# A change to a kernel

A Trainium2 kernel in raw Bass. Each change is traced through the code before it is run; then its result is given, and at the end why.

## The inputs

From the reference program:

~~~python
D_MODEL = 1024
BATCH = 1
SEQ = 256
DEPTH = 2
N_MEM = 256
POOL_WINDOWS = (2, 4, 8, 16)
N_POOL_GROUPS = 4
POOL_WIDTH = D_MODEL // 2
POOL_GROUP = POOL_WIDTH // N_POOL_GROUPS
CONV_WIDTH = D_MODEL // 2
CONV_K = 3
N_XHEADS = 4
XHEAD_DIM = D_MODEL // N_XHEADS
D_FF = 2816
N_EXPERTS = 8
TOP_K = 2
D_FF_EXPERT = 3584
EPS = 1e-6
N_DENSE = (DEPTH + 1) // 2
N_MOE = DEPTH // 2
IN_WIDTH = POOL_WIDTH + 3 * CONV_WIDTH + 2 * D_MODEL
kernel_name = "hybrid_pool_shortconv_xattn_moe"
_drawn_inputs = setup_inputs
def setup_inputs(seed: int = 0) -> dict:
    key = jax.random.key(seed)
    ks = jax.random.split(key, 32)
    f32 = jnp.float32
    def nrm(k, shape, fan_in):
        return jax.random.normal(k, shape, f32) * (fan_in ** -0.5)
    def gain(k, shape):
        return 1.0 + 0.05 * jax.random.normal(k, shape, f32)
    return {
        "x": jax.random.normal(ks[0], (BATCH, SEQ, D_MODEL), f32),
        "mem": jax.random.normal(ks[1], (BATCH, N_MEM, D_MODEL), f32),
        "g_mix": gain(ks[2], (DEPTH, D_MODEL)),
        "w_in": nrm(ks[3], (DEPTH, D_MODEL, IN_WIDTH), D_MODEL),
        "w_pool_group": nrm(ks[4], (DEPTH, N_POOL_GROUPS, POOL_GROUP, POOL_GROUP), POOL_GROUP),
        "pool_scale": gain(ks[5], (DEPTH, POOL_WIDTH)),
        "w_pool_out": nrm(ks[6], (DEPTH, POOL_WIDTH, D_MODEL), POOL_WIDTH),
        "conv_w": nrm(ks[7], (DEPTH, CONV_K, CONV_WIDTH), CONV_K),
        "w_conv_out": nrm(ks[8], (DEPTH, CONV_WIDTH, D_MODEL), CONV_WIDTH),
        "w_mix_out": nrm(ks[9], (DEPTH, D_MODEL, D_MODEL), D_MODEL),
        "g_xattn": gain(ks[10], (DEPTH, D_MODEL)),
        "g_mem": gain(ks[11], (DEPTH, D_MODEL)),
        "w_xq": nrm(ks[12], (DEPTH, D_MODEL, D_MODEL), D_MODEL),
        "w_xk": nrm(ks[13], (DEPTH, D_MODEL, D_MODEL), D_MODEL),
        "w_xv": nrm(ks[14], (DEPTH, D_MODEL, D_MODEL), D_MODEL),
        "w_xo": nrm(ks[15], (DEPTH, D_MODEL, D_MODEL), D_MODEL),
        "g_ffn": gain(ks[16], (DEPTH, D_MODEL)),
        "w_ff_gate": nrm(ks[17], (N_DENSE, D_MODEL, D_FF), D_MODEL),
        "w_ff_up": nrm(ks[18], (N_DENSE, D_MODEL, D_FF), D_MODEL),
        "w_ff_down": nrm(ks[19], (N_DENSE, D_FF, D_MODEL), D_FF),
        "w_router": nrm(ks[20], (N_MOE, D_MODEL, N_EXPERTS), D_MODEL),
        "w_e_gate": nrm(ks[21], (N_MOE, N_EXPERTS, D_MODEL, D_FF_EXPERT), D_MODEL),
        "w_e_up": nrm(ks[22], (N_MOE, N_EXPERTS, D_MODEL, D_FF_EXPERT), D_MODEL),
        "w_e_down": nrm(ks[23], (N_MOE, N_EXPERTS, D_FF_EXPERT, D_MODEL), D_FF_EXPERT),
        "g_final": gain(ks[24], (D_MODEL,)),
    }
def setup_inputs(seed=0):
    import zlib
    import numpy as np
    out = dict(_drawn_inputs(seed))
    spreads = {}
    factors = {'g_xattn': 3.273, 'g_mem': 2.887}
    for name, (base, spread) in spreads.items():
        noise = np.random.default_rng([zlib.crc32(name.encode()), seed]).standard_normal(out[name].shape)
        drawn = base * np.exp(spread * noise) if base else spread * noise
        out[name] = __import__('jax').numpy.asarray(drawn.astype(out[name].dtype))
    for name, factor in factors.items():
        out[name] = (out[name] * factor).astype(out[name].dtype)
    return out
~~~

## The kernel

This version passes the check below. Parts that the changes do not touch are left out, as marked.

~~~python
import concourse.bass as bass
from concourse import mybir
F32 = mybir.dt.float32
F32R = mybir.dt.float32r
I32 = mybir.dt.int32
ALU = mybir.AluOpType
ACT = mybir.ActivationFunctionType
AX_X = mybir.AxisListType.X
P = 128
EPS = 1e-6
UNIT = 2048
RAW = 6
# ... lines 13 to 25 left out
def trunk(nc, a, out):
    SEQ, D = a["x"].shape[1:]
    DEPTH = a["w_in"].shape[0]
    NT, KD = SEQ // P, D // P
# ... lines 30 to 32 left out
    NE, DFE = a["w_e_gate"].shape[1], a["w_e_gate"].shape[3]
# ... lines 34 to 80 left out
    G_MIX, G_XATTN, G_MEM, G_FFN = (i * DEPTH * KD for i in range(4))
    R_CONV = 4 * DEPTH * KD
    R_SCALE = R_CONV + DEPTH * CK * NG
    ROWS = R_SCALE + DEPTH * NG
# ... lines 85 to 87 left out
    place_of = {}
    def place(name, shape, dt, where=None):
        size = 4
        for s in shape[1:]:
            size *= s
        if where is None:
            where = at["top"]
            at["top"] += (size + 63) // 64 * 64
        place_of[name] = where
        return nc.alloc_sbuf_tensor_at(name, shape, dt, offset=where)
# ... lines 98 to 100 left out
    Mh = place("mem_hi", [P, KD, SEQ], F32R)
    Ml = place("mem_lo", [P, KD, SEQ], F32R)
# ... lines 103 to 120 left out
    cT = place("consts_t", [P, ROWS], F32)
    inv = place("inv_count", [P, NG, PAD], F32)
    wpg = place("w_group", [P, NG, P], F32)
    wrt = place("w_rout", [P, KD, NE], F32)
# ... lines 125 to 139 left out
    cg = place("c_gateT", [P, NG, SEQ], F32, sc)
    bg = place("b_gateT", [P, NG, SEQ], F32, sc + 4096)
    up = place("u_pool_pad", [P, NG, PAD + SEQ], F32, sc + 8192)
    s1 = place("win_sum1", [P, NG, PAD + SEQ], F32, sc + 12544)
    s2 = place("win_sum2", [P, NG, PAD + SEQ], F32, sc + 16896)
    pp = place("pooledT", [P, NG, SEQ], F32, sc + 21248)
    zc = place("conv_in_pad", [P, NG, CK - 1 + SEQ], F32, sc + 25344)
    qT = place("qT", [P, KD, SEQ], F32, sc)
    pr = place("probs", [P, NH, NT, SEQ], F32, sc + 8192)
    pT = place("probsT", [P, NH, NT, SEQ], F32, sc + 16384)
    Fh = place("ff_hi", [P, FT, SEQ], F32R, sc)
    Fl = place("ff_lo", [P, FT, SEQ], F32R, sc + FT * SEQ * 4)
    st2 = [place(f"ff_tmp{i}", [P, 4, SEQ], F32, sc + 22528 + 4096 * i) for i in range(2)]
    hg = place("h_tok", [P, NT, D], F32, place_of["kT"])
    m0 = moe_top
    def moe(name, shape, dt, region):
        t = place(name, shape, dt, region[0])
        n = 4
        for s in shape[1:]:
            n *= s
        region[0] += (n + 63) // 64 * 64
        assert region[0] <= region[1], name
        return t
    work = [m0, m0 + 6144]
    fixed = [m0 + 6144, m0 + 8192]
    small = [place_of["w_group"], place_of["w_group"] + 2048]
    tables = [place_of["act_tok1"], place_of["act_tok1"] + 2048]
    late = [place_of["a_hi"], place_of["a_hi"] + 8192]
    act_t = moe("act_tok", [P, SG * WIDE[0]], F32, work)
    y32 = place("y_slots", [P, D], F32, m0)
    gbc = place("g_rows", [P, D], F32, m0)
# ... lines 171 to 177 stand in the diff
    lgt = moe("logits", [P, NT, NE], F32, small)
    pos = moe("rank", [P, NT, NE], F32, small)
    gate = moe("gate", [P, NT, NE], F32, small)
    posv = moe("rank_of_visit", [P, NT, COLS], F32, small)
    gatev = moe("gate_of_visit", [P, NT, COLS], F32, small)
    above, within = [moe(f"rank_{n}", [P, NT, NE], F32, small) for n in ("above", "within")]
    first = moe("first_spilled", [P, NT, 1], F32, small)
    table = [moe(f"table{i}", [P, NE, NE], F32, tables) for i in range(3)]
    row = [moe(f"row{i}", [P, NE], F32, tables) for i in range(7)]
    e_iota = moe("expert_iota", [P, NE], F32, tables)
    rank_of = moe("rank_of_visit_no", [P, NE], F32, tables)
    by_load = moe("rank_by_load", [P, NE], F32, tables)
    eid = moe("expert_of_visit", [P, NE], I32, tables)
    nvis = moe("last_visit", [P, 1], I32, tables)
    gc = moe("gate_slot", [P, 1], F32, tables)
    first_silu = moe("first_silu", [P, 1], F32, tables)
    he = moe("h_slots", [P, KD, 2, CAP], F32, late)
# ... lines 195 to 200 stand in the diff
    yl = place("y_lo", [P, D], F32R, place_of["mem_hi"] + 4096)
    aT = [place("actT", [P, SG * WIDE[0] // P, P], F32, place_of["mem_hi"]),
          place("actT_end", [P, SG * WIDE[1] // P, P], F32, m0)]
    gfin = place("g_final_rows", [P, D], F32, ring)
# ... lines 205 to 213 left out
    def end_of(w, g):
        return max(i for i, o in enumerate(order) if o[:2] == (w, g)) + 1
# ... lines 216 to 225 left out
    def covered(i):
        other = range(TURN, BODY) if i < TURN else range(TURN)
        return max(n for n in other if span[n][0] < span[i][1])
# ... lines 229 to 235 stand in the diff
        tail_xg tail_o tail_o1 gfin_loaded stored""".split()
    import contextlib
    with contextlib.ExitStack() as ctx:
        ctx.enter_context(nc.sbuf_tensor("arena", [P, arena_size // 4], F32))
        ps = ctx.enter_context(nc.psum_tensor("ps", [P, 8, 512], F32))
# ... lines 241 to 244 left out
        tp_free = [ctx.enter_context(nc.semaphore(f"tp_free{i}")) for i in range(2)]
# ... lines 246 to 248 left out
        def tiles_of(c, n=4):
            return pair(c)[:, 0:n * SEQ].rearrange("p (d t) -> p d t", t=SEQ)
        def bank(b):
            return ps[:, b, :]
# ... lines 253 to 282 left out
        with nc.Block() as block:
            @block.sync
            def _(sp):
# ... lines 286 to 308 left out
                sp.dma_start(wrt[:], a["w_router"][0].rearrange("(k p) e -> p k e", p=P)).then_inc(s["wrt_loaded"], 16)
                for u in range(4, U0):
                    if u == q_start[0] + 4:
                        sp.wait_ge(s["merged_ready"], 2)
# ... lines 313 to 316 left out
                sp.wait_ge(s["merged_ready"], 2 * DEPTH)
# ... lines 318 to 339 left out
                def trunk_left(block):
# ... lines 341 to 344 left out
                    elif block == 7:
                        sp.wait_ge(s["scores_done"], NH * DEPTH)
                    elif block == 8:
                        sp.wait_ge(s["o_done"], NH * DEPTH)
# ... lines 349 to 377 left out
            def _(pool):
                chain = [0]
                def link(ins):
                    chain[0] += 1
                    ins.then_inc(s["pool_chain"], 1)
                    pool.wait_ge(s["pool_chain"], chain[0])
# ... lines 384 to 393 left out
                def root(n, parts):
                    pool.wait_ge(s["sumsq_ready"], parts)
# ... lines 396 to 409 left out
                pool.wait_ge(s["merged_ready"], 2 * DEPTH)
# ... lines 411 to 428 left out
                pool.wait_ge(s["hg_ready"], NT)
# ... lines 430 to 482 left out
            def _(act):
                p = At()
                def copy(dst, src, scale=1.0):
                    return act.activation(dst, src, ACT.Copy, scale=scale)
                def split_to(u):
                    while p.u <= min(u, U0 - 1):
# ... lines 489 to 493 left out
                        copy(whi[n % SPL][:, 0:size], raw[n % RAW][:, 0:size]).then_inc(s["hi_ready"], 1)
# ... lines 495 to 512 left out
                def evac_norm(dst, row, lo=0, hi=KD // 2):
                    for kk in range(lo, hi):
                        act.wait_ge(s["tp_done"], p.q + 1)
                        src = bank(6 + p.q % 2).rearrange("p (k t) -> p k t", k=2)
                        for k in range(2):
                            ins = copy(dst[:, 2 * kk + k, :], src[:, k, :], cT[:, row + 2 * kk + k:row + 2 * kk + k + 1])
                        ins.then_inc(s["hi_evac"], 1)
                        p.q += 1
# ... lines 521 to 536 left out
                copy(cT[:], bank(7)[:, 0:ROWS]).then_inc(s["consts_used"], 1)
# ... lines 538 to 546 left out
                for c in range(2):
# ... lines 548 to 550 left out
                    copy(kT[:, 4 * c:4 * c + 4, :], tiles_of(p.c)).then_inc(pair_free[p.c % 3], 1)
# ... lines 552 to 554 left out
                copy(cols(vv, 0), pair(p.c).rearrange("p (t n) -> p t n", t=NT)).then_inc(pair_free[p.c % 3], 1)
                p.c += 1
                for l in range(DEPTH):
                    ue += 2
                    chunk_in(ue)
                    copy(up[:, :, PAD:], tiles_of(p.c)).then_inc(pair_free[p.c % 3], 1)
# ... lines 561 to 563 left out
                    copy(cg[:, :, :], tiles_of(p.c)).then_inc(pair_free[p.c % 3], 1)
# ... lines 565 to 567 left out
                    copy(bg[:, :, :], tiles_of(p.c)).then_inc(pair_free[p.c % 3], 1)
                    p.c += 2
                    ue += 2
                    for i in range(4):
# ... lines 572 to 576 left out
                        if i == 1:
                            act.wait_ge(s["conv_ready"], l + 1)
                            copy(Bh[:, 4:8, :], cg[:, :, :]).then_inc(s["hi_evac"], 1)
# ... lines 580 to 588 left out
                    for c in range(2):
                        split_to(ue + 3 + c)
                        act.wait_ge(s["merged_f"], 2 * l + c + 1)
                        copy(Ah[:, 4 * c:4 * c + 4, :], gT[:, 4 * c:4 * c + 4, :]).then_inc(s["hi_evac"], 1)
# ... lines 593 to 603 left out
                    copy(cols(vv, 1), pair(p.c).rearrange("p (t n) -> p t n", t=NT)).then_inc(pair_free[p.c % 3], 1)
# ... lines 605 to 616 left out
                    def probs_t(h):
                        act.wait_ge(s["tp_done"], p.q + 1)
                        copy(pT[:, h, :, :], bank(6 + p.q % 2).rearrange("p (m t) -> p m t", m=NT)
                             ).then_inc(tp_free[p.q % 2], 1)
                        p.q += 1
                    for h in range(NH):
                        act.wait_ge(s["max_ready"], NH * l + h + 1)
                        src = bank(2 * ((p.c + h // 2) % 3) + h % 2).rearrange("p (t m) -> p t m", t=NT)
# ... lines 625 to 627 left out
                        ins.then_inc(s["exp_done"], 1)
# ... lines 629 to 631 left out
                    def o_hi(h):
                        act.wait_ge(s["o_done"], NH * l + h + 1)
                        src = bank(2 * ((p.c + h // 2) % 3) + h % 2).rearrange("p (d t) -> p d t", d=2)
                        copy(Ah[:, 2 * h:2 * h + 2, :], src).then_inc(s["hi_evac"], 1)
# ... lines 636 to 643 left out
                    if l == 0:
                        evac_norm(Mh, G_MEM + KD, 0, 2)
                        split_to(ue + 3)
                        evac_norm(Mh, G_MEM + KD, 2, 4)
# ... lines 648 to 657 stand in the diff
                        for t in range(NT):
                            if t == 0:
                                act.wait_ge(s["x_half"], x_sumsq.n)
                            else:
# ... lines 662 to 668 stand in the diff
                        for c in range(2):
                            ue += 2
                            if c:
                                norm_in(Ah, G_FFN, ue)
                            chunk_in(ue)
                            copy(kT[:, 4 * c:4 * c + 4, :], tiles_of(p.c)).then_inc(pair_free[p.c % 3], 1)
                            p.c += 1
                        for f in range(2):
                            for i, (c0, n) in enumerate(FCH):
# ... lines 678 to 686 left out
                                copy(Fh[:, 4 * i:4 * i + nf, :], st2[i % 2][:, 0:nf, :]).then_inc(s["hi_evac"], 1)
# ... lines 688 to 697 left out
                        copy(cols(vv, 0), pair(p.c).rearrange("p (t n) -> p t n", t=NT)).then_inc(pair_free[p.c % 3], 1)
                        p.c += 1
                def gathered(v, paired):
                    act.wait_ge(s["g_done"], every(v, 2, 3 + paired) if paired is not None else 1)
# ... lines 702 to 713 left out
                def y_hi(v, n_groups):
# ... lines 715 to 720 left out
                    for c, done in enumerate(("yact_done", "ydve_done")):
                        act.wait_ge(s[done], every(v, 1, 1))
                        copy(yh[0:used, c * C:(c + 1) * C], y32[0:used, c * C:(c + 1) * C], gc[0:used, 0:1]).then_inc(s["yhi_ready"], 1)
# ... lines 724 to 747 left out
                copy(h_hi[:], hg[:]).then_inc(s["h_hi_ready"], 1)
# ... lines 749 to 760 left out
            def _(dve):
                p = At()
                chain = [0]
                def link(ins):
                    chain[0] += 1
                    ins.then_inc(s["dve_chain"], 1)
                    dve.wait_ge(s["dve_chain"], chain[0])
# ... lines 768 to 775 left out
                def minus(dst, src, hi):
                    return dve.tensor_tensor(dst, src, hi.bitcast(F32), ALU.subtract)
# ... lines 778 to 780 left out
                def normalize(src, dst):
                    dve.wait_ge(s["rstd_ready"], p.n + 1)
                    for t in range(NT):
                        dve.tensor_scalar(dst[:, t, :], src[:, t, :], rstd[:, p.n, t:t + 1], None, ALU.mult
                                          ).then_inc(s["xn_ready"], 1)
                    p.n += 1
                def evac_norm(dst, hi, row, k0=0, k1=KD // 2):
                    for kk in range(k0, k1):
                        hi_wait()
                        src = bank(6 + p.q % 2).rearrange("p (k t) -> p k t", k=2)
                        for k in range(2):
                            n = 2 * kk + k
                            ins = dve.scalar_tensor_tensor(out=dst[:, n, :], in0=src[:, k, :],
                                                           scalar=cT[:, row + n:row + n + 1],
                                                           in1=hi[:, n, :].bitcast(F32), op0=ALU.mult, op1=ALU.subtract)
                        ins.then_inc(tp_free[p.q % 2], 1)
                        p.q += 1
                def norm_in(dst, hi, row, ue):
                    split_to(ue + 1)
                    evac_norm(dst, hi, row, 0, 2)
                    split_to(ue + 2)
                    evac_norm(dst, hi, row, 2, 4)
                    p.c += 1
                def x_add(ue):
# ... lines 805 to 809 left out
                    if c == 0:
                        dve.tensor_tensor(cols(x, c), cols(x, c), src, ALU.add).then_inc(pair_free[p.c % 3], 1)
                    else:
                        for t in range(NT):
                            xs = x[:, t, C:]
                            dve.tensor_tensor(xs, xs, src[:, t, :], ALU.add
                                              ).then_inc(pair_free[p.c % 3] if t else s["x_half"], 1)
                    p.c += 1
# ... lines 818 to 823 stand in the diff
                dve.wait_ge(s["consts_used"], 1)
                split_to(0)
                evac_norm(Ml, Mh, G_MEM)
# ... lines 827 to 834 left out
                for l in range(DEPTH):
# ... lines 836 to 839 left out
                    E = PAD + SEQ
                    link(dve.tensor_tensor(s1[:, :, 1:], up[:, :, 1:], up[:, :, 0:E - 1], ALU.add))
                    link(dve.tensor_tensor(s2[:, 1:, 3:], s1[:, 1:, 3:], s1[:, 1:, 1:E - 2], ALU.add))
                    ue += 2
                    split_to(ue + 2)
                    link(dve.tensor_tensor(s1[:, 2:, 7:], s2[:, 2:, 7:], s2[:, 2:, 3:E - 4], ALU.add))
                    link(dve.tensor_tensor(s2[:, 3:, PAD:], s1[:, 3:, PAD:], s1[:, 3:, PAD - 8:E - 8], ALU.add))
                    for g, w in enumerate(WINDOWS):
                        src = (s1, s2)[g % 2]
                        last = dve.scalar_tensor_tensor(out=pp[:, g, :], in0=src[:, g, PAD:], scalar=1.0 / w,
                                                        in1=up[:, g, PAD:], op0=ALU.mult, op1=ALU.subtract)
# ... lines 851 to 853 left out
                    for g in range(NG):
                        src = (s1, s2)[g % 2]
                        last = dve.tensor_tensor(pp[:, g, 0:PAD], src[:, g, PAD:2 * PAD], inv[:, g, :], ALU.mult)
# ... lines 857 to 879 left out
                    dve.tensor_tensor(cg[:], cg[:], bg[:], ALU.mult).then_inc(s["conv_ready"], 1)
# ... lines 881 to 883 left out
                    minus(Bl[:, 4:8, :], cg[:], Bh[:, 4:8, :]).then_inc(s["yc_ready"], 1)
# ... lines 885 to 896 left out
                    for c in range(4):
# ... lines 898 to 906 left out
                        if c >= 2:
                            dve.wait_ge(free(p.c - 1), u_free(p.c - 1))
                            m = gT[:, 4 * (c - 2):4 * (c - 2) + 4, :]
                            dve.tensor_tensor(m, m, g, ALU.add).then_inc(s["merged_f"], 1)
                            split_to(ue + 2)
                            hi_wait()
                            minus(Al[:, 4 * (c - 2):4 * (c - 2) + 4, :], m, Ah[:, 4 * (c - 2):4 * (c - 2) + 4, :]
                                  ).then_inc(s["merged_ready"], 1)
# ... lines 915 to 923 left out
                    for h in range(NH + 1):
                        if h < NH:
                            dve.wait_ge(s["scores_done"], NH * l + h + 1)
                            src = bank(2 * ((p.c + h // 2) % 3) + h % 2).rearrange("p (t m) -> p t m", t=NT)
                            link(dve.tensor_reduce(mx[:, l, h, :], src, AX_X, ALU.max))
                            dve.tensor_scalar(nmx[:, l, h, :], mx[:, l, h, :], -1.0, None, ALU.mult
# ... lines 930 to 933 left out
                        dve.wait_ge(s["exp_done"], NH * l + h + 1)
                        link(dve.reciprocal(rs[:, l, h, :], sm[:, l, h, :]))
                        for t in range(NT):
                            ins = dve.tensor_scalar(pr[:, h, t, :], pr[:, h, t, :], rs[:, l, h, t:t + 1], None, ALU.mult)
                            if t == 0 and h % 2:
                                ins.then_inc(pair_free[(p.c + h // 2) % 3], 1)
                        ins.then_inc(s["probs_ready"], 1)
                    p.c += 2
                    p.q += NH
                    for h in range(NH):
                        hi_wait()
                        src = bank(2 * ((p.c + h // 2) % 3) + h % 2).rearrange("p (d t) -> p d t", d=2)
                        ins = minus(Al[:, 2 * h:2 * h + 2, :], src, Ah[:, 2 * h:2 * h + 2, :])
                        ins.then_inc(pair_free[(p.c + h // 2) % 3] if h % 2 else s["o_ready"], 1)
                    p.c += 2
                    ue += 2
                    if l == 0:
# ... lines 951 to 953 left out
                        evac_norm(Ml, Mh, G_MEM + KD, 0, 2)
                        split_to(ue + 3)
                        evac_norm(Ml, Mh, G_MEM + KD, 2, 4)
                    else:
# ... lines 958 to 966 stand in the diff
                        ue += 2
                        split_to(ue + 2)
                        p.c += 1
                        ue += 2
                        norm_in(Al, Ah, G_FFN, ue)
                        for f in range(2):
                            for i, (c0, n) in enumerate(FCH):
# ... lines 974 to 982 left out
                                ins = dve.tensor_tensor(t_, t_, tiles_of(p.c, nf), ALU.mult)
                                ins.then_inc(free(p.c), 1)
                                hi_wait()
                                minus(Fl[:, 4 * i:4 * i + nf, :], t_, Fh[:, 4 * i:4 * i + nf, :]).then_inc(s["ff_ready"], 1)
# ... lines 987 to 989 left out
                                x_add(ue)
                        normalize(x, xn)
                        ue += 2
# ... lines 993 to 999 stand in the diff
                    dve.scalar_tensor_tensor(out=hg[:, t, :], in0=x[:, t, :], scalar=rstd[:, NORMS - 2, t:t + 1], in1=gbc[:],
                                             op0=ALU.mult, op1=ALU.mult).then_inc(s["hg_ready"], 1)
# ... lines 1002 to 1011 stand in the diff
                        last = dve.scalar_tensor_tensor(out=tmp[:, t, :], in0=src[:, t, :], scalar=top[:, t:t + 1],
                                                        in1=rev[:, t, :], op0=ALU.is_equal, op1=ALU.mult)
                    link(last)
                    link(dve.tensor_reduce(r[:], tmp[:], AX_X, ALU.max))
                    for t in range(NT):
                        last = dve.tensor_scalar(hot[:, t, :], rev[:, t, :], r[:, t:t + 1], None, ALU.is_equal)
                    link(last)
                first_max(lg, rc[0], rt[0], rt[1], rc[4])
# ... lines 1020 to 1026 stand in the diff
                    for t in range(NT):
                        ins = dve.tensor_scalar(S[:, t, hf, :], iota[:], ranks[:, t, n], None, ALU.is_equal)
                    ins.then_inc(s["s_ready"], 1)
                def gathered(v, paired):
                    dve.wait_ge(s["g_done"], every(v, 2, 4 + 2 * paired) if paired is not None else 2)
                    if paired is None:
                        dve.tensor_copy(he[:, 4:, 1, :], bank(4).rearrange("p (k c) -> p k c", c=P)[:, :, 0:CAP]
# ... lines 1034 to 1039 left out
                def y_lo(v, n_groups):
# ... lines 1041 to 1046 left out
                    for c in range(2):
                        cc = slice(c * C, (c + 1) * C)
                        dve.wait_ge(s["yhi_ready"], every(v, 2, c + 1))
                        dve.scalar_tensor_tensor(out=yl[0:used, cc], in0=y32[0:used, cc], scalar=gc[0:used, 0:1],
                                                 in1=yh[0:used, cc].bitcast(F32), op0=ALU.mult, op1=ALU.subtract).then_inc(s["y_ready"], 1)
                def add_piece(n, v):
# ... lines 1053 to 1055 left out
                    dve.tensor_tensor(xs, xs, bank(SCATTER_BANKS[n]), ALU.add).then_inc(s["xadd_done"], 1)
                def slot_rows(v):
                    dve.wait_ge(s["ts_done"], every(v, 1, 1))
                    dve.tensor_copy(ST[:], bank(5)[:, 0:SEQ])
                    dve.tensor_copy(gc[:], bank(5)[:, SEQ:SEQ + 1]).then_inc(s["st_ready"], 1)
                def act_rows(g, v, n_groups):
# ... lines 1062 to 1065 left out
                    dve.tensor_tensor(rows_, rows_, ps[:, 3:3 + n_groups, 0:n].rearrange("p h (c b) -> p h b c", c=P),
                                      ALU.mult).then_inc(s["act_ready"], 1)
# ... lines 1068 to 1085 left out
                    if paired or (more and not isinstance(v, int)):
                        gathered(v, 1 if paired else 0)
                dve.wait_ge(s["rank_done"], 1)
                rk = bank(0)[:, 0:NT * NE].rearrange("p (t e) -> p t e", t=NT)
# ... lines 1090 to 1095 stand in the diff
                dve.memset(ST[:].bitcast(F32), 0.0)
                dve.memset(ps[:, 6:8, :], 0.0).then_inc(s["zero_done"], 1)
                gathered(0, None)
                dve.wait_ge(s["exp2_done"], 1)
                link(dve.tensor_scalar(rc[4][:], rc[3][:], 1.0, None, ALU.add))
                link(dve.reciprocal(rc[5][:], rc[4][:]))
                link(dve.tensor_tensor(rc[6][:], rc[3][:], rc[5][:], ALU.mult))
                for t in range(NT):
                    last = dve.tensor_scalar(rt[5][:, t, :], rt[3][:, t, :], rc[6][:, t:t + 1], None, ALU.mult)
                link(last)
                for t in range(NT):
                    ins = dve.scalar_tensor_tensor(out=gate[:, t, :], in0=rt[0][:, t, :], scalar=rc[5][:, t:t + 1],
                                                   in1=rt[5][:, t, :], op0=ALU.mult, op1=ALU.add)
# ... lines 1109 to 1117 left out
            def _(pe):
# ... lines 1119 to 1123 left out
                def parts(u):
# ... lines 1125 to 1176 left out
                def take_bank():
                    if tpn[p.q % 2]:
                        pe.wait_ge(tp_free[p.q % 2], tpn[p.q % 2])
                    tpn[p.q % 2] += 1
                tpn = [0, 0]
                def transposes(src, lo, hi):
                    for kk in range(lo, hi):
# ... lines 1184 to 1191 left out
                        ins.then_inc(s["tp_done"], 1)
# ... lines 1193 to 1195 left out
                def normed(q0):
                    seen = set()
                    def ready(k):
                        q = q0 + k // 2
                        if q not in seen:
                            seen.add(q)
                            pe.wait_ge(tp_free[q % 2], q // 2 + 1)
                    return ready
                def keep_clock(n):
                    take_pair()
                    for _ in range(n):
                        pe.matmul(pair(p.c)[:, 0:P], ident[:], ident[:], start=True, stop=True)
# ... lines 1208 to 1211 left out
                pe.transpose(bank(7)[:, 0:P], rows[:], ident[:]).then_inc(s["consts_done"], 1)
# ... lines 1213 to 1224 left out
                for l in range(DEPTH):
# ... lines 1226 to 1253 left out
                    def probs_t(h):
                        pe.wait_ge(s["probs_ready"], NH * l + h + 1)
# ... lines 1256 to 1260 left out
                        ins.then_inc(s["tp_done"], 1)
# ... lines 1262 to 1279 left out
                    def head_out(h):
# ... lines 1281 to 1283 left out
                        pe.wait_ge(tp_free[q % 2], q // 2 + 1)
# ... lines 1285 to 1289 left out
                        ins.then_inc(s["o_done"], 1)
# ... lines 1291 to 1298 left out
                    def ready(k):
                        h = k // 2
                        if h not in seen:
                            seen.add(h)
# ... lines 1303 to 1305 left out
                            else:
                                pe.wait_ge(s["o_ready"], NH // 2 * l + h // 2 + 1)
                    chunk_n(2, XA, ready)
                    q_mem = p.q
                    if l == 0:
# ... lines 1311 to 1318 left out
                        for f in range(2):
# ... lines 1320 to 1323 left out
                            r = once(s["ff_ready"], lambda k: 3 * f + k // 4 + 1)
# ... lines 1325 to 1328 left out
                        transposes(xn, 2, 4)
                    else:
                        ready = normed(p.q)
# ... lines 1332 to 1337 stand in the diff
                                        landed(t)
                                    for k in range(2):
                                        n = 2 * kk + k
                                        ins = pe.transpose(b[:, k, t * P:(t + 1) * P], x[:, t, n * P:(n + 1) * P], ident[:])
                                ins.then_inc(s["tp_done"], 1)
# ... lines 1343 to 1348 left out
                            else:
                                pe.wait_ge(pair_free[(p.c - 1) % 3], u_free(p.c - 1))
                        chunk_n(2, XA, already, early=lambda: transposes_x(0, 2, first_half))
# ... lines 1352 to 1375 stand in the diff
                pe.matmul(bank(0)[:, 0:2 * NE], tri[:], both, start=True, stop=False, skip_group_check=True)
                pe.matmul(bank(0)[:, NE:2 * NE], ones[:], sel[:, 0, :], start=False, stop=True, skip_group_check=True
                          ).then_inc(s["rank_done"], 1)
# ... lines 1379 to 1391 stand in the diff
                    for k in range(KD):
                        o = bank(2 + k // 2)[:, (k % 2) * 2 * P:(k % 2 + 1) * 2 * P]
                        for m, h in enumerate((h_hi, h_lo)):
# ... lines 1395 to 1397 left out
                        if k % 4 == 3 or (paired and k % 2):
                            ins.then_inc(s["g_done"], 1)
                def unit_landed(i, v):
                    pe.wait_ge(moe_loaded[i], landed(v))
                def gate_up(i, v, n_groups):
# ... lines 1403 to 1417 left out
                    for h in range(n_groups):
                        for q in range(4):
                            ins = pe.matmul(ps[q * QP:(q + 1) * QP, b0 + h, 0:n], he[:, k, hf, h * QP:(h + 1) * QP],
                                            w[:, q * n:(q + 1) * n], start=k == 0, stop=k == KD - 1, skip_group_check=True)
# ... lines 1422 to 1428 left out
                def down(i, v, n_groups):
# ... lines 1430 to 1436 left out
                    for k in range(n):
                        for h in range(n_groups):
                            lhs = aT[g][:, h * r + b0 + k, q0 * QP:(q0 + 1) * QP]
                            for q in range(4):
                                ins = pe.matmul(o[q * QP:(q + 1) * QP, h * 256:(h + 1) * 256], lhs,
                                                w[:, k, q * 256:(q + 1) * 256],
                                                start=g == 0 and part == 0 and k == 0 and h % 2 == 0,
                                                stop=i == BODY - 1 and k == n - 1, skip_group_check=True)
                    ins.then_inc(s["unit_used"], 1)
                def scatter(v, after_groups):
# ... lines 1447 to 1449 left out
                    for n, b in enumerate(SCATTER_BANKS):
                        t, c = n // 2, n % 2
                        for m, y in enumerate((yh, yl)):
                            ins = pe.matmul(bank(b), ST[0:used, t * P:(t + 1) * P], y[0:used, c * C:(c + 1) * C],
                                            start=m == 0, stop=m == 1)
                        ins.then_inc(s["sc_done"], 1)
                def slot_t(v):
                    pe.wait_ge(s["gatev_ready"], 1)
                    for t in range(NT):
                        pe.transpose(bank(5)[:, t * P:(t + 1) * P], S[:, t, half(v), :].bitcast(F32), ident[:])
                    for t in range(NT):
                        ins = pe.matmul(bank(5)[:, SEQ:SEQ + 1], S[:, t, half(v), :].bitcast(F32),
# ... lines 1462 to 1468 stand in the diff
                def visit(v, n_groups=SG, after_groups=SG, more=True):
                    for i in range(BODY):
                        (down if order[i][0] == "down" else gate_up)(i, v, n_groups)
# ... lines 1472 to 1490 left out
        with nc.Block() as block:
            @block.scalar
            def _(act):
# ... lines 1494 to 1498 left out
                for c, done in enumerate(("tail_y32", "tail_y32d")):
# ... lines 1500 to 1510 left out
            def _(dve):
# ... lines 1512 to 1521 left out
                for n, (c, t) in enumerate(PIECES):
                    dve.wait_ge(s["tail_sc"], n + 1)
                    xs = x[:, t, c * C:(c + 1) * C]
                    dve.tensor_tensor(xs, xs, bank(n), ALU.add).then_inc(s["tail_x"], 1)
# ... lines 1526 to 1528 left out
                dve.scalar_tensor_tensor(out=hg[:, 0, :], in0=x[:, 0, :], scalar=rstd[:, 8, 0:1], in1=gfin[:],
                                         op0=ALU.mult, op1=ALU.mult).then_inc(s["tail_o"], 1)
                dve.tensor_tensor(hg[:, 1, :], x[:, 1, :], gfin[:], ALU.mult).then_inc(s["tail_xg"], 1)
# ... lines 1532 to 1575 left out
~~~

## The check

Each version is built for the chip and then run in the instruction-level simulator with its race detector on. The run must end, and the outputs must be finite and agree with the reference within bounds. A version can fail by a data race, a semaphore race, a deadlock, NaN or inf, wrong values, a read of memory that it has not written, or a refusal by the build. The simulator fills memory that was never written with NaN and refuses most reads of bytes that still belong to an earlier tile. The race detector takes semaphore waits and drains, with what follows from them, as order. Queue order serves between TensorE's matmuls and transposes, except in the row-tile case below; on another engine it does not order a compute instruction's write after an earlier compute instruction's read, whatever the distance. It also counts as data races, when nothing orders them, two engines on one PSUM bank and 32-partition quadrant, reads included; two matmuls from different row tiles of one tiling mode into one bank and quadrant; and two Pool instructions in which different Q7 cores both read or both write the same 16 partitions, the cores being counted from each operand's start partition. A wait on an engine's compute instruction covers its earlier compute instructions. Most reads of SBUF or PSUM bytes last written under another tensor's name are refused, padding included.

## Change 1, to the kernel above

~~~diff
--- before.py
+++ after.py
@@ -171,7 +171,6 @@
     iota = moe("iota_slots", [P, P], F32, fixed)
     tri = moe("strict_upper", [P, P], F32, fixed)
     ones = moe("ones", [P, P], F32, fixed)
-    wr2 = moe("w_rout_parts", [P, KD, 2 * NE], F32R, fixed)
     rev = moe("rev_index", [P, NT, NE], F32, small)
     rt = [moe(f"route{i}", [P, NT, NE], F32, small) for i in range(6)]
     rc = [moe(f"route_c{i}", [P, NT], F32, small) for i in range(9)]
@@ -195,6 +194,7 @@
     S = moe("sel_tok", [P, NT, 2, P], F32R, late)
     ST = place("sel_slot", [P, SEQ], F32R, place_of["strict_upper"])
     assert place_of["ones"] == place_of["strict_upper"] + 512
+    xT = place("x_t", [P, KD, SEQ], F32, place_of["mem_hi"])
     h_hi = place("h_hi", [P, NT, D], F32R, place_of["mem_lo"])
     h_lo = place("h_lo", [P, NT, D], F32R, place_of["kT"])
     yh = place("y_hi", [P, D], F32R, place_of["mem_hi"])
@@ -229,7 +229,7 @@
     names = """const_loaded mem_loaded mem_t1_loaded x_loaded wpg_loaded wrt_loaded gbc_loaded setup_done
         consts_done consts_used hi_ready lo_ready unit_used sumsq_ready rstd_ready xn_ready tp_done hi_evac
         pads_ready pooled_ready group_done conv_ready yc_ready merged_f merged_ready scores_done max_ready
-        exp_done probs_ready o_done o_ready ff_ready dve_chain pool_chain wrh_ready wrl_ready
+        exp_done probs_ready o_done o_ready ff_ready dve_chain pool_chain xt_ready
         x_half count_done hg_ready logits_done hot_ready gatev_ready sel_ready rank_done exp2_done visits_ready count_ready eid_ready table_ready gate_ready
         zero_done h_hi_ready h_lo_ready t_done g_done sc_done ts_done silu_ready he0_ready he1_ready yact_done ydve_done yhi_ready act_ready
         actT_ready y_ready xadd_done st_ready s_ready tail_y32 tail_y32d tail_y tail_yl tail_sc tail_x tail_ss tail_r
@@ -648,10 +648,13 @@
                     ue += 2
                     split_to(ue + 2)
                     if l == DEPTH - 1:
-                        act.wait_ge(s["wrt_loaded"], 16)
-                        act.wait_ge(s["merged_ready"], 2 * DEPTH)
-                        copy(wr2[:, :, 0:NE], wrt[:]).then_inc(s["wrh_ready"], 1)
-                        evac_norm(Mh, G_FFN + KD, 0, 2)
+                        def evac_x(lo, hi):
+                            for kk in range(lo, hi):
+                                act.wait_ge(s["tp_done"], p.q + 1)
+                                row = G_FFN + KD + 2 * kk
+                                copy(xT[:, 2 * kk, :], bank(6 + p.q % 2)[:, 0:SEQ], cT[:, row:row + 1]).then_inc(s["xt_ready"], 1)
+                                p.q += 1
+                        evac_x(0, 2)
                         act.wait_ge(pair_free[(p.c - 2) % 3], u_free(p.c - 2))
                         sumsq(x, x_junk, 0)
                         x_sumsq.n += 1
@@ -662,7 +665,7 @@
                                 act.wait_ge(pair_free[(p.c - 1) % 3], u_free(p.c - 1))
                             sumsq(x, x_junk, 1, (t,))
                         p.n += 1
-                        evac_norm(Mh, G_FFN + KD, 2, 4)
+                        evac_x(2, 4)
                     else:
                         x_sumsq()
                     if l == 0:
@@ -818,6 +821,13 @@
                 x_add.n = 0
                 def free(c):
                     return pair_free[c % 3]
+                def evac_x(lo, hi):
+                    for kk in range(lo, hi):
+                        dve.wait_ge(s["tp_done"], p.q + 1)
+                        row = G_FFN + KD + 2 * kk + 1
+                        dve.tensor_scalar(xT[:, 2 * kk + 1, :], bank(6 + p.q % 2)[:, SEQ:], cT[:, row:row + 1], None, ALU.mult
+                                          ).then_inc(tp_free[p.q % 2], 1)
+                        p.q += 1
                 dve.wait_ge(s["setup_done"], 1)
                 link(dve.reciprocal(inv[:], inv[:]))
                 normalize(xm, xm)
@@ -958,9 +968,7 @@
                         x_add(ue)
                     ue += 2
                     if l == DEPTH - 1:
-                        evac_norm(Ml, Mh, G_FFN + KD, 0, 2)
-                        dve.wait_ge(s["wrh_ready"], 1)
-                        minus(wr2[:, :, NE:], wrt[:], wr2[:, :, 0:NE]).then_inc(s["wrl_ready"], 1)
+                        evac_x(0, 2)
                     x_add(ue)
                     if l == 0:
                         normalize(x, xn)
@@ -993,7 +1001,7 @@
                         norm_in(Al, Ah, G_MIX + KD, ue)
                 for c in range(p.c - 3, p.c):
                     dve.wait_ge(free(c), u_free(c))
-                evac_norm(Ml, Mh, G_FFN + KD, 2, 4)
+                evac_x(2, 4)
                 dve.wait_ge(s["rstd_ready"], p.n + 1)
                 dve.wait_ge(s["gbc_loaded"], 16)
                 def h_rows(t):
@@ -1002,10 +1010,8 @@
                 h_rows(0)
                 dve.wait_ge(s["setup_done"], 2)
                 dve.wait_ge(s["logits_done"], 1)
-                parts = bank(3)[:, 0:2 * NT * NE].rearrange("p (t h e) -> p t h e", t=NT, h=2)
                 lg = lgt[:]
-                link(dve.tensor_copy(lg, parts[:, :, 0, :]))
-                link(dve.tensor_tensor(lg, lg, parts[:, :, 1, :], ALU.add))
+                link(dve.tensor_copy(lg, bank(3)[:, 0:NT * NE].rearrange("p (t e) -> p t e", t=NT)))
                 def first_max(src, top, hot, tmp, r):
                     link(dve.tensor_reduce(top[:], src, AX_X, ALU.max))
                     for t in range(NT):
@@ -1020,7 +1026,6 @@
                 link(dve.scalar_tensor_tensor(out=rt[2][:], in0=rt[0][:], scalar=-BIG, in1=lg, op0=ALU.mult, op1=ALU.add))
                 first_max(rt[2][:], rc[1], rt[3], rt[1], rc[5])
                 dve.tensor_tensor(rt[4][:], rt[0][:], rt[3][:], ALU.add).then_inc(s["hot_ready"], 1)
-                h_rows(1)
                 link(dve.tensor_tensor(rc[8][:], rc[1][:], rc[0][:], ALU.subtract))
                 dve.tensor_tensor(rc[2][:], rc[8][:], rstd[:, NORMS - 2, :], ALU.mult).then_inc(s["sel_ready"], 1)
                 def select(n, ranks, hf):
@@ -1090,6 +1095,7 @@
                 link(dve.scalar_tensor_tensor(out=pos[:], in0=rk, scalar=1.0, in1=rt[4][:], op0=ALU.add,
                                               op1=ALU.mult))
                 select(slice(FIRST, FIRST + 1), pos, 1)
+                h_rows(1)
                 dve.wait_ge(s["count_done"], 1)
                 dve.tensor_copy(rt[1][:], bank(1)[:, 0:NT * NE].rearrange("p (t e) -> p t e", t=NT)
                                 ).then_inc(s["count_ready"], 1)
@@ -1332,6 +1338,8 @@
                         def transposes_x(lo, hi, landed):
                             for kk in range(lo, hi):
                                 take_bank()
+                                if kk >= 2:
+                                    pe.wait_ge(s["xt_ready"], kk - 1)
                                 b = bank(6 + p.q % 2).rearrange("p (k t) -> p k t", k=2)
                                 for t in range(NT):
                                     if kk == lo:
@@ -1352,24 +1360,24 @@
                         assert p.c % 3 == 1
                 def logits(k):
                     ready(k)
-                    for n, h in enumerate((Mh, Ml)):
-                        for t in range(NT):
-                            ins = pe.matmul(bank(3)[:, 2 * t * NE:2 * (t + 1) * NE], h[:, k, t * P:(t + 1) * P], wr2[:, k, :],
-                                            start=k == 0 and n == 0 and t == 0, stop=k == KD - 1 and n == 1,
-                                            skip_group_check=True)
+                    if k % 2 == 0:
+                        pe.wait_ge(s["xt_ready"], k // 2 + 1)
+                    for t in range(NT):
+                        ins = pe.matmul(bank(3)[:, t * NE:(t + 1) * NE], xT[:, k, t * P:(t + 1) * P], wrt[:, k, :],
+                                        start=k == 0 and t == 0, stop=k == KD - 1, skip_group_check=True)
                     return ins
                 take_pair()
-                pe.wait_ge(s["wrl_ready"], 1)
+                pe.wait_ge(s["wrt_loaded"], 16)
                 for k in range(KD // 2):
                     logits(k)
                 transposes_x(2, 4, second_half)
-                keep_clock(8)
+                keep_clock(2)
                 for k in range(KD // 2, KD):
                     ins = logits(k)
                 ins.then_inc(s["logits_done"], 1)
                 for c in range(p.c - 3, p.c):
                     pe.wait_ge(pair_free[c % 3], c // 3 + 1)
-                keep_clock(20)
+                keep_clock(14)
                 pe.wait_ge(s["hot_ready"], 1)
                 sel = rt[4]
                 both = sel[:].rearrange("p t e -> p (t e)")
@@ -1379,13 +1387,14 @@
                 pe.matmul(bank(1)[:, 0:2 * NE], ones[:], both, start=True, stop=True).then_inc(s["count_done"], 1)
                 def gather_first():
                     pe.wait_ge(s["s_ready"], 1)
-                    for k in range(KD):
-                        o = bank(3 + k // 4)[:, (k % 4) * P:(k % 4 + 1) * P]
-                        for t in range(NT):
+                    for t in range(NT):
+                        pe.wait_ge(s["hg_ready"], t + 1)
+                        for k in range(KD):
+                            o = bank(3 + k // 4)[:, (k % 4) * P:(k % 4 + 1) * P]
                             ins = pe.matmul(o, hg[:, t, k * P:(k + 1) * P], S[:, t, 1, :].bitcast(F32),
-                                            start=t == 0, stop=t == NT - 1)
-                        if k % 4 == 3:
-                            ins.then_inc(s["g_done"], 1)
+                                            start=t == 0 and k % 4 == 0, stop=t == NT - 1, skip_group_check=True)
+                            if t == NT - 1 and k % 4 == 3:
+                                ins.then_inc(s["g_done"], 1)
                 def gather(n, paired):
                     pe.wait_ge(s["s_ready"], n)
                     pe.wait_ge(s["h_lo_ready"], 1)
@@ -1462,7 +1471,6 @@
                                         gatev[:, t, bass.ds(every(v, 1, 0), 1)], start=t == 0, stop=t == NT - 1)
                     ins.then_inc(s["ts_done"], 1)
                 keep_clock(4)
-                pe.wait_ge(s["hg_ready"], NT)
                 gather_first()
                 pe.wait_ge(s["zero_done"], 1)
                 pe.wait_ge(s["count_ready"], 1)
~~~

### Trace

1. Hunks in diff order.
 - `wr2` is removed from region `fixed`.
 - `xT` [P, KD, SEQ] F32 is added at `place_of["mem_hi"]`.
 - Semaphores `wrh_ready` and `wrl_ready` go; `xt_ready` comes.
 - ScalarE, last layer: the `wrt` split, two waits and `evac_norm(Mh, ...)` give way to `evac_x`, which writes even `xT` rows from the first half of bank 6 or 7.
 - The same on ScalarE for kk 2 and 3.
 - VectorE: a new `evac_x` writes odd `xT` rows from the second half of the same bank and increments `tp_free`. It replaces three uses of `evac_norm(Ml, Mh, ...)` and `minus`.
 - VectorE: the logits copy reads 16 columns of bank 3; `h_rows(1)` moves after `select`.
 - PE: `transposes_x` gains a wait on `xt_ready`.
 - PE: logits become one fp32 matmul per (k, t); `keep_clock` counts shrink.
 - PE: `gather_first` runs t outside k, with one start per bank and `hg_ready` waits inside. The later `hg_ready` wait is dropped.

2. Space and names. `xT` takes 8 × 256 × 4 = 8192 bytes per partition, exactly the size of `Mh` at that offset, so it stays clear of `mem_lo`. Rows 0, 2, 4, 6 come from ScalarE and rows 1, 3, 5, 7 from VectorE, all under the name `xT`. Removing `wr2` only frees the last 8 × 16 × 4 = 512 bytes of the 2048-byte `fixed` region. Nothing printed is allocated there after it, so no tensor moves.

3. Are the old `Mh` bytes still in use when `xT` is written? The last printed fill is `evac_norm(Mh, G_MEM + KD, ...)` at l = 0, for layer 1's memory projections. The matmuls that read it precede the transposes of `transposes_x` on PE. MATMULs complete in program order as the Trainium skill's tensor engine page states, and each `evac_x` waits on `tp_done`. VectorE's own reads of `Mh` ended with `tp_free` increments that PE's `take_bank` waited on before later transposes. Both kinds of earlier read are ordered before the new writes.

4. ScalarE `evac_x(0, 2)`, first trip, with q the first transpose number:
 `act.wait_ge(s["tp_done"], p.q + 1)`, then `copy(xT[:, 2 * kk, :], bank(6 + p.q % 2)[:, 0:SEQ], ...)`. At kk = 0 it reads columns 0 to 255 of bank 6 + q % 2 on 128 partitions, writes row 0, and increments `xt_ready` to 1. The scale is a [P, 1] operand at row G_FFN + KD + 0, as the layout requires.

5. VectorE `evac_x(0, 2)`, first trip:
 `dve.wait_ge(s["tp_done"], p.q + 1)`, then `dve.tensor_scalar(xT[:, 2 * kk + 1, :], bank(6 + p.q % 2)[:, SEQ:], ...)`. It reads columns 256 to 511 of the same bank on 128 partitions and increments `tp_free[q % 2]`. `bank(b)` is `ps[:, b, :]` over [P, 8, 512] F32, so one bank is 512 fp32 columns, 2 KiB. The two halves are one bank and all four quadrants.

6. Does anything order those two reads? In the replaced code VectorE called `hi_wait()` inside `evac_norm`, and ScalarE incremented `hi_evac` after its copies, so VectorE read the bank only after ScalarE. The new VectorE function waits on `tp_done` alone, never on `xt_ready`. The new ScalarE function likewise waits only on `tp_done`, never on `tp_free`. Both are released by the same PE increment.

7. Could an order follow indirectly for kk = 0? After the transpose of number q, ScalarE's next action is the read itself, with `xt_ready` increment after it. PE is the only printed waiter on `xt_ready`: `if kk >= 2: pe.wait_ge(s["xt_ready"], kk - 1)` and the waits in `logits`. VectorE's read at kk = 0 does not wait for any PE instruction later than `tp_done` q + 1, so no path runs ScalarE read → VectorE read. In the reverse direction, VectorE's `tp_free` increment is consumed by PE only afterwards, and ScalarE's read at kk = 0 waits on nothing after it. The pair is unordered.

8. Middle trip, kk = 1: bank 6 + (q + 1) % 2, with waits on `tp_done` at q + 2 on both sides. The same pair appears. Last trip, kk = 3: VectorE has waited first on `free(c)` for three pairs, and ScalarE has run `sumsq` in between. These fix lower bounds before the transposes are consumed, yet add no printed wait from one evacuation to the other. The kk = 0 pair already suffices.

9. Do disjoint columns excuse it? The Trainium skill's PSUM page says ScalarE reading with VectorE reading on one bank × quadrant raises `PSUM_COLLISION`, disjoint columns included, and colliding readers mostly get wrong data. The check also names two engines on one bank and quadrant, reads included. The suspicion stands as a fault.

10. Reuse of banks 6 and 7 by PE. For kk = 2, `take_bank` waits on VectorE's release of the bank and `xt_ready` ≥ 1 covers ScalarE's kk = 0 read. For kk = 3, `xt_ready` ≥ 2 covers kk = 1. VectorE's `memset(ps[:, 6:8, :], 0.0)` comes after `logits_done`, and `logits(6)` waited for `xt_ready` ≥ 4. No further race there.

11. Logits. k = 0 waits `xt_ready` 1, k = 6 waits 4; odd k relies on `ready(k)` → `tp_free`, incremented by VectorE after its row. `wrt` is fully loaded by the `wrt_loaded` ≥ 16 wait. Bank 3 receives 8 columns per t: start only at k = 0, t = 0 clears the bits, t = 1 then overwrites clear columns 8 to 15, and later k accumulate. The copy `bank(3)[:, 0:NT * NE]` matches this layout. Operands are fp32 on both sides.

12. Does the wait in `transposes_x` deadlock? For kk = 2 it needs ScalarE's kk = 0 copy, which needs only `tp_done` of the first transpose. It is already past, since `logits(0)` waited for it. No cycle.

13. `gather_first`. Banks 3 and 4 each get a start at t = 0, k = 0 or 4; k = 1 to 3 overwrite clear bits in their own columns; t = 1 accumulates. `g_done` still rises twice, at k = 3 and k = 7 of t = 1. VectorE's read of bank 3 precedes `s_ready`, which PE waits on. `h_rows(1)` follows `select` on VectorE with no printed wait on `gather_first` before it, and raises `hg_ready` to 2 before `gathered(0, None)` waits on `g_done`. No cycle.

14. Counts: ScalarE drops four `hi_evac` increments and VectorE drops four `hi_wait` calls, so those stay paired. The body of `hi_wait` is left out, but the new `evac_x` does not call it, so that gap does not affect step 7.

15. Weighing. The data layout, accumulation and counters close. The unordered ScalarE and VectorE reads of one PSUM bank at kk = 0 are certain in the ordering graph, whatever the timing, and are met before the logits. The forecast is a data race by PSUM bank conflict.

Verdict before the run: it fails with a data race (chance of passing: 4 in 100).

### Result

The version failed with a data race.

~~~text
PsumBankConflict: PSUM bank conflict (core 0): Activation READ(ps) and the earlier DVE READ(ps) both use PSUM bank 6, partitions 0-31, and nothing orders them: the earlier instruction is DVE instruction #344 and engine Activation is only synchronized with DVE instructions through #343.
Prior Instruction I-4314 : DVE TensorScalarPtr wait:S[tp_done]>=37 out=[dt.float32@x_t_153_set+256:[[2048, 128], [1, 256]]] in=[dt.float32@ps_set+3328:[[4096, 128], [1, 256]], dt.float32@consts_t_72_set+57:[[96, 128], [1, 1]]] op0=AluOpType.mult reverse0=False op1=AluOpType.bypass reverse1=False apply_transpose=False is_tensor_scalar_addr=False is_scalar_tensor_tensor=False is_tensor_tensor_scan=False negate_second_output=False  update:S[tp_free0]++1
Current Instruction I-3446 : ACT Activation wait:S[tp_done]>=37 out=[dt.float32@x_t_153_set:[[2048, 128], [1, 256]]] in=[dt.float32@ps_set+3072:[[4096, 128], [1, 256]], 0, dt.float32@consts_t_72_set+56:[[96, 128], [1, 1]], 0] func=ActivationFunctionType.Copy  update:S[xt_ready]++1
~~~

## Trying a fix

Steps 6 and 7 found it: DVE I-4314 and Activation I-3446 both wait only for `tp_done` >= 37, then read halves of PSUM bank 6. VectorE's `evac_x` must instead wait for `xt_ready`, which covers every trip and, through `tp_free`, PE's reuse.

~~~diff
--- before.py
+++ after.py
@@ -824,5 +824,5 @@
                 def evac_x(lo, hi):
                     for kk in range(lo, hi):
-                        dve.wait_ge(s["tp_done"], p.q + 1)
+                        dve.wait_ge(s["xt_ready"], kk + 1)
                         row = G_FFN + KD + 2 * kk + 1
                         dve.tensor_scalar(xT[:, 2 * kk + 1, :], bank(6 + p.q % 2)[:, SEQ:], cT[:, row:row + 1], None, ALU.mult
~~~

ScalarE raises `xt_ready` to kk + 1 after its read, and that read waited for the transposes, so VectorE's read follows both. The four increments match waits 1 to 4. ScalarE's copies need nothing that VectorE does after its own evacuation of the same trip, so no cycle appears. The remaining risk is a fault hidden behind the first one, in the moved `h_rows(1)` or `gather_first`, where neighbouring lines are left out. Chance of passing: 87 in 100.

The patched version passed the check.

The run confirms that VectorE's wait on `xt_ready` removes the reported race in the simulator; the patched version was not run on a chip. The patch cures the fault and gives up the overlap of the two reads of one bank. The cause's "must instead wait" is too strong: ScalarE's `evac_x` could wait for VectorE's read instead. PE's `xt_ready` waits stayed in place, so the run does not show whether they are still needed.

## Why change 1 failed

The check requires an order between two engines on one PSUM bank and quadrant, even when both read. Before the change, VectorE's `hi_wait()`, whose body is left out, most likely waited for ScalarE's `hi_evac` increment and so gave that order. On a chip, the Trainium skill's PSUM page measures overlapping ScalarE and VectorE reads there as `PSUM_COLLISION` with mostly wrong data, disjoint columns included. How often this kernel would hit it is not run.

The trace in hindsight. Steps 5 to 7 decided it and hold. The pass of the patched version, which keeps the 8-column logits, the `gather_first` order and the place of `xT`, settles for the simulator the doubts closed in steps 2, 3, 11 and 13. It keeps PE's `xt_ready` waits too, so steps 10 and 12 are settled there as well, with one more order between the two readers than they had. The pairs of step 8 at kk = 1 and kk = 3 are likely the same fault, since the message names only the first, and the patched wait orders them too. Step 14 mentions the left-out body of `hi_wait`, and the finding does not rest on it.

To carry over. When a change splits the evacuation of one PSUM bank and 32-partition quadrant between ScalarE and VectorE, check for a path of semaphore waits or drains from one engine's read to the other's. Disjoint columns and a common wait on the producer give no order, whereas a wait on the first reader's own increment does.
